# A change to a kernel

A Trainium2 kernel in raw Bass. Each change is traced through the code before it is run; then its result is given, and at the end why.

## The inputs

From the reference program:

~~~python
D_MODEL = 1024
BATCH = 1
SEQ = 256
DEPTH = 2
DEC_BATCH = 1
DEC_SEQ = 256
PAST_LEN = 128
HA = 8
D_NOPE = 64
D_ROPE = 32
D_V = 64
D_CQ = 384
D_C = 256
ROPE_BASE = 10000.0
QB = 128
MLA_SCALE = (D_NOPE + D_ROPE) ** -0.5
HB = 8
KVB = 2
GQ = HB // KVB
HD = 64
WINDOW = 128
WB = 128
WIN_SCALE = HD ** -0.5
NUM_BUCKETS = 32
MAX_DIST = 128
N_GROUPS = 4
EPG = 8
N_EXPERTS = N_GROUPS * EPG
TOP_K = 2
D_EXPERT = 256
MOE_BLK = 256
SPLITS = [D_CQ, D_CQ + D_C, D_CQ + D_C + D_ROPE,
          D_CQ + D_C + D_ROPE + HB * HD,
          D_CQ + D_C + D_ROPE + HB * HD + KVB * HD,
          D_CQ + D_C + D_ROPE + HB * HD + 2 * KVB * HD,
          D_CQ + D_C + D_ROPE + HB * HD + 2 * KVB * HD + D_MODEL]
N_IN = SPLITS[-1] + D_MODEL
EPS = 1e-6
NEG = -1e30
kernel_name = 'hybrid_mla_wingqa_hiermoe_encoder'
_drawn_inputs = setup_inputs
def setup_inputs(seed: int = 0) -> dict:
    key = jax.random.key(seed)
    ks = jax.random.split(key, 24)
    L, D, F, E = DEPTH, D_MODEL, D_EXPERT, N_EXPERTS
    def nrm(k, shape, scale):
        return jax.random.normal(k, shape, jnp.float32) * scale
    return {
        'x_prompt': nrm(ks[0], (BATCH, SEQ, D), 1.0),
        'x_sample': nrm(ks[1], (DEC_BATCH, DEC_SEQ, D), 1.0),
        'rel_bias': nrm(ks[2], (NUM_BUCKETS, HB), 0.5),
        'ln_mix': 1.0 + nrm(ks[3], (L, D), 0.02),
        'w_in': nrm(ks[4], (L, D, N_IN), D ** -0.5),
        'ln_cq': 1.0 + nrm(ks[5], (L, D_CQ), 0.02),
        'ln_ckv': 1.0 + nrm(ks[6], (L, D_C), 0.02),
        'w_uq': nrm(ks[7], (L, D_CQ, HA * (D_NOPE + D_ROPE)), D_CQ ** -0.5),
        'w_ukv': nrm(ks[8], (L, D_C, HA * (D_NOPE + D_V)), D_C ** -0.5),
        'w_oa': nrm(ks[9], (L, HA * D_V, D), (HA * D_V) ** -0.5),
        'sink': nrm(ks[10], (L, HB), 0.5),
        'w_ob': nrm(ks[11], (L, HB * HD, D), (HB * HD) ** -0.5),
        'w_out': nrm(ks[12], (L, D, D), D ** -0.5),
        'ln_ffn': 1.0 + nrm(ks[13], (L, D), 0.02),
        'w_gr': nrm(ks[14], (L, D, N_GROUPS), D ** -0.5),
        'b_gr': nrm(ks[15], (L, N_GROUPS), 0.01),
        'w_er': nrm(ks[16], (L, D, E), D ** -0.5),
        'b_er': nrm(ks[17], (L, E), 0.01),
        'w_gate': nrm(ks[18], (L, E, D, F), D ** -0.5),
        'w_up': nrm(ks[19], (L, E, D, F), D ** -0.5),
        'w_down': nrm(ks[20], (L, E, F, D), F ** -0.5),
        'ln_final': 1.0 + nrm(ks[21], (D,), 0.02),
    }
def setup_inputs(seed=0):
    import zlib
    import numpy as np
    out = dict(_drawn_inputs(seed))
    spreads = {}
    factors = {'ln_mix': 3.139,
     'ln_cq': 4.628,
     'sink': 41.064,
     'b_gr': 11.657,
     'ln_final': 20.648,
     'b_er': 3.184}
    for name, (base, spread) in spreads.items():
        noise = np.random.default_rng([zlib.crc32(name.encode()), seed]).standard_normal(out[name].shape)
        drawn = base * np.exp(spread * noise) if base else spread * noise
        out[name] = __import__('jax').numpy.asarray(drawn.astype(out[name].dtype))
    for name, factor in factors.items():
        out[name] = (out[name] * factor).astype(out[name].dtype)
    return out
~~~

## The kernel

This version passes the check below. Parts that the changes do not touch are left out, as marked.

~~~python
from contextlib import ExitStack
import numpy as np
import concourse.bass as bass
from concourse import mybir
F32 = mybir.dt.float32
F32R = mybir.dt.float32r
I32 = mybir.dt.int32
ALU = mybir.AluOpType
ACT = mybir.ActivationFunctionType
AX = mybir.AxisListType
P = 128
D = 1024
L = 2
S = 256
T = 2 * S
C = T // P
KD = D // P
H = 8
NOPE, ROPE, DV = 64, 32, 64
D_CQ, D_C = 384, 256
KVB, HD = 2, 64
N_IN = 3488
N_TOK = D_CQ + D_C + ROPE
COL_QB = N_TOK
COL_KB = COL_QB + H * HD
COL_VB = COL_KB + KVB * HD
COL_GA = COL_VB + KVB * HD
COL_GB = COL_GA + D
MLA_SCALE = (NOPE + ROPE) ** -0.5
WIN_SCALE = HD ** -0.5
WINDOW = 128
BUCKETS, MAX_DIST = 32, 128
NG, EPG = 4, 8
NE = NG * EPG
F = 256
FC = F // P
EPS = 1e-6
NEG = -1e30
BLK = 64
MAX_PASS = T // BLK
PAIRS = NE // 2
GROUPS = NE // 4
SLOT = 6144
TW = 3 * P
RING = 2 * SLOT
USED = 15
SPLITS = 5 + KD + 4
PARTS = ((D_CQ, N_TOK - D_CQ, 0), (0, D_CQ, 2304), (COL_QB, 256, 5376), (COL_QB + 256, 256, 7424), (COL_KB, 256, 9472))
# ... lines 49 to 57 left out
    half = BUCKETS // 2
# ... lines 59 to 78 left out
def encoder_kernel(nc, x_prompt, x_sample, rel_bias, w_in, ln_cq, ln_ckv, w_uq, w_ukv, w_oa,
# ... lines 80 to 82 left out
    with ctx:
        def sb(name, shape, dt=F32):
            return ctx.enter_context(nc.sbuf_tensor(name, shape, dt))
        def sem(name):
            return ctx.enter_context(nc.semaphore(name))
        bias_by_rel = nc.dram_tensor("bias_by_rel", [H, 4 * P], F32, kind="Internal").ap()
        bias_rows = nc.dram_tensor("bias_rows", [H, P, 4 * P], F32, kind="Internal").ap()
        expert_rows = nc.dram_tensor("expert_rows", [NE * BLK, D], F32, kind="Internal").ap()
        ARENA = 33800
        ring = sb("ring", [P, RING])
        ring_address = nc.sbuf_base - 4 * RING
        arena = sb("arena", [P, ARENA])
        arena_address = nc.sbuf_base - 4 * ARENA
        def place(at, n):
            return ring[:, at:at + n] if at < RING else arena[:, at - RING:at - RING + n]
        def split_place(name, at, n):
            address = ring_address + 4 * at if at < RING else arena_address + 4 * (at - RING)
            return nc.alloc_sbuf_tensor_at(name, [P, n], F32R, offset=address)[:, :]
# ... lines 101 to 117 left out
        def take(n, at=None):
            if at is None:
                at = Place.at
                Place.at += n
            return arena[:, at:at + n], at
        soft, soft_at = take(2 * 4 * 257)
        probT, _ = take(2 * 4 * P * 2)
        hT_, hT_at = take(KD * T)
        bias_, _ = take(H * TW)
        ffn_at = Place.at
        qBT_, qBT_at = take(4 * T)
        kz_, _ = take(4 * T)
        vB_, _ = take(C * P)
        cT_, cT_at = take(5 * T)
        vA_, _ = take(C * H * DV)
        qk_, qk_at = take(8 * T)
        oT_, oT_at = take(2 * 4 * T)
        wq_, wq_at = take(3 * H * P)
        wk_, _ = take(2 * H * NOPE)
        kr4_, _ = take(C * P)
        rope_rows, _ = take(T)
        end_mix = Place.at
        htok_, _ = take(C * D, at=soft_at)
        ctok_, _ = take(C * N_TOK, at=oT_at)
        gates_, _ = take(4 * T, at=soft_at)
        makings, _ = take(4 * T, at=wq_at)
        Place.at = ffn_at
        slots23, slots23_at = take(2 * SLOT)
        xsT_, _ = take(2 * KD * P)
        sel_, _ = take(2 * C * P)
        seltmp_, _ = take(C * P)
        silu_, _ = take(2 * F)
        hid_, _ = take(2 * F)
        hidT_, _ = take(2 * FC * P)
        ysb_, _ = take(2 * D, at=hT_at)
        yg_, _ = take(2 * C * D, at=slots23_at)
        route_, _ = take(1600)
        logitsT, _ = take(T)
        end_ffn = Place.at
        assert max(end_ffn, end_mix) <= ARENA, (end_ffn, end_mix)
        def split_rows(name, at):
            return split_place(name, RING + at, 8 * T).rearrange("p (k t) -> p k t", k=KD)
        hT_in = split_rows("hT_in_high", qk_at), split_rows("hT_in_low", cT_at)
        hT_gate = split_rows("hT_gate_high", qBT_at), split_rows("hT_gate_low", wq_at)
        merged = split_rows("merged_high", cT_at), split_rows("merged_low", qk_at)
        class Weights:
            def __init__(self, name, at, high_at, n, k):
                self.flat = place(at, n)
                self.raw = self.flat.rearrange("p (k n) -> p k n", k=k)
                self.flat_high = split_place(name + "_high", high_at, n)
                self.flat_low = split_place(name + "_low", at, n)
                self.high = self.flat_high.rearrange("p (k n) -> p k n", k=k)
                self.low = self.flat_low.rearrange("p (k n) -> p k n", k=k)
        in_parts = [Weights(f"w_in{i}", PARTS[i][2], RING + high, PARTS[i][1] * KD, KD)
                    for i, high in enumerate((end_ffn, soft_at, wq_at, wq_at + 2048))]
        k_part = Weights("w_k", PARTS[4][2], RING + soft_at + 3 * T * 2, KD * P, KD)
        v_raw = ring[:, PARTS[4][2] + KD * P:PARTS[4][2] + 2 * KD * P].rearrange("p (k n) -> p k n", k=KD)
        CHUNK = 2 * 4 * P + 2 * KD * P
        gate_parts = [Weights(f"w_gates{b}", CHUNK * b + 1024, 2 * CHUNK + 2048 * b, 2048, 2 * KD) for b in range(2)]
        out_parts = [Weights(f"w_out{i}", at, high, 2048, 4) for i, (at, high) in
                     enumerate(((10240, RING + hT_at), (RING + soft_at + 2048, RING + hT_at + 2048), (0, 6144), (3072, 8192)))]
        uq_raw = ring[:, 0:3 * H * 96].rearrange("p (k n) -> p k n", k=3)
        ukv_raw = ring[:, 2304:2304 + 2 * H * P].rearrange("p (k n) -> p k n", k=2)
        soft = soft.rearrange("p (n c k) -> p n c k", n=2, c=4)
        probT = probT.rearrange("p (n b k i q) -> p n b k i q", n=2, b=2, k=2, i=2)
        hT = hT_.rearrange("p (k t) -> p k t", k=KD)
        win_bias = bias_.rearrange("p (h j) -> p h j", h=H)
# ... lines 185 to 191 left out
        oT = oT_.rearrange("p (m k t) -> p m k t", m=2, k=4)
# ... lines 193 to 208 left out
        def route(at, n, w):
            v = route_[:, at:at + C * n]
            return v.rearrange("p (c n) -> p c n", c=C) if w else v
        def stat(at, n):
            return small[:, at:at + n]
# ... lines 214 to 224 left out
        valid, where, srel, wpass, low = (stat(140 + 8 * i, 8).rearrange("p (k c) -> p k c", k=2) for i in range(5))
        most, npf = stat(180, 1), stat(181, 1)
        overs = stat(184, 8)
        bank = [ctx.enter_context(nc.psum_tensor(f"bank{i}", [P, 512], F32)) for i in range(8)]
# ... lines 229 to 231 left out
        bias_ps, bias_sb, bias_out, bias_rows_out, bias_in = (
            sem("bias_ps"), sem("bias_sb"), sem("bias_out"), sem("bias_rows_out"), sem("bias_in"))
        params_in = sem("params_in")
        in_in = [sem(f"in_in{i}") for i in range(5)]
        uq_in, ukv_in = sem("uq_in"), sem("ukv_in")
        chunk_in = [sem("chunk_in0"), sem("chunk_in1")]
        out_in = [sem(f"out_in{i}") for i in range(4)]
        w_high, w_low = sem("w_high"), sem("w_low")
        hT_low_ready, hT_gate_high, hT_gate_low = sem("hT_low_ready"), sem("hT_gate_high"), sem("hT_gate_low")
        dense_used = sem("dense_used")
        wq_built, wk_built = sem("wq_built"), sem("wk_built")
        sumsq_done, root_done = sem("sumsq_done"), sem("root_done")
        h_ready, hT_ps, hT_act, hT_dve = sem("h_ready"), sem("hT_ps"), sem("hT_act"), sem("hT_dve")
# ... lines 245 to 251 left out
        o_ps, oT_done = sem("o_ps"), sem("oT_done")
# ... lines 253 to 273 left out
        HEADS = 2 * H
        NZ, NZ_OUT = 17, 9
        NZ_K = 12
        PROJ_BEFORE = {13: 10}
        PROJ_AFTER = {1: 0, 2: 1, 3: 2, 4: 3, 5: 4, 6: 5, 9: 6, 10: 7, 11: 8, 12: 9, 13: 11}
        N_PARAM = 7
        IN_ORDER = {0: 0, 1: 1, 2: 2, 4: 3, 3: 4}
        def chunk_split(j):
            return 5 + j + (j >= 4) + (j >= 5)
        def out_split(i):
            return (9, 11, 15, 16)[i]
        def z_tile(t):
            if t < 4:
                return ctok[:, t, D_CQ:N_TOK], N_TOK - D_CQ
            if t < 8:
                return ctok[:, t - 4, 0:D_CQ], D_CQ
            if t < NZ_K:
                return qBT[:, t - 8, :], T
            return vB[:, t - NZ_K - 1, :], P
        def cT_bank(t):
            return bank[t if t < 4 else t - 2]
        def z_bank(t):
            return bank[4 + t % 4]
        block = ctx.enter_context(nc.Block())
        @block.sync
        def _(sp):
# ... lines 300 to 309 left out
            with sp.Fori(0, L) as l:
                def rows(w):
                    return w[bass.ds(l, 1)].rearrange("a r n -> (a r) n")
# ... lines 313 to 315 left out
                for i, (col, n, at) in enumerate(PARTS[0:4]):
                    sp.dma_start(in_parts[i].raw, w_in_l[:, :, col:col + n]).then_inc(in_in[i], 16)
                sp.dma_start(k_part.raw, w_in_l[:, :, COL_KB:COL_VB]).then_inc(in_in[4], 16)
                sp.dma_start(v_raw, w_in_l[:, :, COL_VB:COL_GA]).then_inc(in_in[4], 16)
                for dst, src in ((ln_cq_b, ln_cq), (ln_ckv_b, ln_ckv),
                                 (b_router[:, 0:NG], b_gr), (b_router[:, NG:], b_er), (sink_b[:, :], sink)):
                    sp.dma_start(dst, src[bass.ds(l, 1)].broadcast_to([P, src.shape[1]])).then_inc(params_in, 16)
                sp.dma_start(w_router[:, :, 0:NG], rows(w_gr).rearrange("(p k) n -> p k n", k=KD)).then_inc(params_in, 16)
                sp.dma_start(w_router[:, :, NG:], rows(w_er).rearrange("(p k) n -> p k n", k=KD)).then_inc(params_in, 16)
                sp.wait_ge(dense_used, l * USED + 1)
                sp.nop(nofuse=True)
                sp.dma_start(uq_raw, rows(w_uq).rearrange("(k p) n -> p k n", p=P)).then_inc(uq_in, 16)
                sp.dma_start(gain, gains[bass.ds(l * 2 + 1, 1)].broadcast_to([P, D])).then_inc(gain_in, 16)
                sp.wait_ge(dense_used, l * USED + 2)
                sp.nop(nofuse=True)
                sp.dma_start(ukv_raw, rows(w_ukv).rearrange("(k p) n -> p k n", p=P)).then_inc(ukv_in, 16)
                def load_out(i):
                    n, k = i // 2, i % 2
                    sp.dma_start(out_parts[i].raw, rows(w_out).rearrange("(k p) n -> p k n", p=P)[:, 4 * k:4 * k + 4, n * 512:(n + 1) * 512]).then_inc(out_in[i], 16)
                sp.wait_ge(dense_used, l * USED + 5)
                sp.nop(nofuse=True)
                load_out(0)
                for j in range(KD):
                    if j == 0:
                        sp.wait_ge(dense_used, l * USED + 6)
                        sp.nop(nofuse=True)
                        sp.wait_ge(wq_built, l + 1)
# ... lines 343 to 345 left out
                    if j == 2:
                        sp.wait_ge(o_ps, l * H + H)
                        sp.nop(nofuse=True)
                        load_out(1)
                    if j >= 2:
                        sp.wait_ge(dense_used, l * USED + 5 + j)
                        sp.nop(nofuse=True)
                    cols, at = j * P, CHUNK * (j % 2)
                    for i, w in enumerate((w_oa, w_ob)):
                        sp.dma_start(ring[:, at + i * 512:at + (i + 1) * 512].rearrange("p (k n) -> p k n", k=4),
                                     rows(w).rearrange("(k p) n -> p k n", p=P)[:, :, cols:cols + P]).then_inc(chunk_in[j % 2], 16)
                    for i, c0 in enumerate((COL_GA, COL_GB)):
                        sp.dma_start(gate_parts[j % 2].raw[:, i * KD:(i + 1) * KD, :], w_in_l[:, :, c0 + cols:c0 + cols + P]).then_inc(chunk_in[j % 2], 16)
                for i in (2, 3):
                    sp.wait_ge(dense_used, l * USED + 11 + i)
                    sp.nop(nofuse=True)
                    load_out(i)
                def load_pair(e, s, used):
                    if used is not None:
                        sp.wait_ge(gate_up_used, used)
                        sp.nop(nofuse=True)
                    for i in range(2):
                        for m, w in enumerate((w_gate, w_up)):
                            src = w[bass.ds(l, 1), bass.ds(e + i, 1)].rearrange("a b (p k) f -> (a b p) (k f)", k=KD)
                            sp.dma_start(slot[s + i][:, 2048 * m:2048 * (m + 1)], src).then_inc(gate_up_in[s + i], 16)
                    if used is not None:
                        sp.wait_ge(pair_used, used + 1)
                        sp.nop(nofuse=True)
                    for i in range(2):
                        src = w_down[bass.ds(l, 1), bass.ds(e + i, 1)].rearrange("a b (k p) d -> p (a b k) d", p=P)
                        sp.dma_start(slot[s + i][:, 4096:6144].rearrange("p (k d) -> p k d", k=FC), src).then_inc(down_in[s + i], 16)
# ... lines 377 to 406 left out
        def _(pool):
# ... lines 408 to 416 left out
            with pool.Fori(0, L) as l:
# ... lines 418 to 422 left out
                for c in range(C):
                    tok = slice(c * P, (c + 1) * P)
                    pool.wait_ge(hT_act, l * 8 + c + 1)
                    pool.wait_ge(hT_dve, l * 8 + c + 1)
                    pool.tensor_tensor(hT_in[1][:, :, tok], hT[:, :, tok], hT_in[0][:, :, tok], ALU.subtract).then_inc(hT_low_ready, 1)
                with pool.If(l < 1):
                    pool.wait_ge(bias_out, 16)
                    for h in range(H):
                        pool.dma_start(bias_rows[h], bias_by_rel[h:h + 1, :].broadcast_to([P, 4 * P])).then_inc(bias_rows_out, 16)
                    pool.wait_ge(bias_rows_out, 16 * H)
                    for h in range(H):
                        band = bass.AP(bias_rows.tensor, h * P * 4 * P + P - 1, [[4 * P - 1, P], [1, TW]])
                        pool.dma_start(win_bias[:, h, :], band).then_inc(bias_in, 16)
                raw = uq_raw.rearrange("p k (h n) -> p k h n", h=H)
                pool.wait_ge(dense_used, l * USED + 4)
                pool.wait_ge(uq_in, l * 16 + 16)
                pool.nop(nofuse=True)
# ... lines 440 to 480 left out
        def _(act):
# ... lines 482 to 487 left out
            def high_part(part, loaded, count):
                act.wait_ge(loaded, count)
                act.activation(part.flat_high, part.flat, ACT.Copy).then_inc(w_high, 1)
            def norm(ns, chunk_ready, transposed=True, split=False):
                for c in range(C + 1):
                    if c < C:
                        chunk_ready(c)
                        act.activation(htok_flat[:, c, :], x[:, c, :], ACT.Square, accum_out=sumsq[:, c:c + 1])
                        act.drain()
                        act.activation(root[:, c:c + 1], sumsq[:, c:c + 1], ACT.Sqrt, bias=eps, scale=1.0 / D).then_inc(root_done, 1)
                    if transposed and c >= 1:
                        i = 2 * (c - 1)
                        act.wait_ge(hT_ps, ns * 8 + i + 1)
                        copied = act.activation(hT[:, 0:4, (c - 1) * P:c * P],
                                                bank[i % 4][:, :].rearrange("p (k t) -> p k t", k=4), ACT.Copy)
                        if split:
                            copied = act.activation(hT_in[0][:, 0:4, (c - 1) * P:c * P],
                                                    bank[i % 4][:, :].rearrange("p (k t) -> p k t", k=4), ACT.Copy)
                        copied.then_inc(hT_act, 1)
# ... lines 507 to 509 left out
            with act.Fori(0, L) as l:
                def x_ready(c):
                    act.wait_ge(x_in[c], 16)
                    act.wait_ge(layer_done, l * C + c + 1)
# ... lines 514 to 543 left out
                for t in (0, 2, 4):
                    act.wait_ge(cT_ps, l * 6 + t + 1)
                    act.activation(cT[:, t, :], cT_bank(t)[:, :], ACT.Copy).then_inc(cT_act, 1)
                def value_copy(c):
                    act.wait_ge(v_ps, l * C + c + 1)
                    act.activation(vA[:, c, :], bank[4 + c % 3][:, :], ACT.Copy).then_inc(v_done, 1)
                def high_chunk(j):
                    if j >= 2:
                        act.wait_ge(dense_used, l * USED + 5 + j)
                    high_part(gate_parts[j % 2], chunk_in[j % 2], (l * 4 + j // 2 + 1) * 64)
                def proj_copy(t):
                    j, kind = t // 3, t % 3
                    act.wait_ge(proj_ps, l * 12 + t + 1)
                    if kind == 0:
                        act.activation(kh[0:64, j % 2, 0, :], bank[7][0:64, :], ACT.Copy).then_inc(proj_act, 1)
                    elif kind == 1:
                        act.activation(qh[0:64, j % 2, 0, :], bank[7][0:64, :], ACT.Copy).then_inc(proj_act, 1)
                    else:
                        act.activation(qh[64:128, j % 2, 1, :], bank[7][64:128, :], ACT.Copy).then_inc(proj_act, 1)
                for n in range(HEADS + 3):
                    if 2 <= n < HEADS + 2:
                        m = n - 2
                        act.wait_ge(probT_ps, l * HEADS + m + 1)
                        for b in range(2):
                            act.activation(probT[:, m % 2, b].rearrange("p k i q -> p (k i q)"), bank[4 + b][:, :], ACT.Copy)
                        act.drain().then_inc(probT_done, 1)
                    if n >= 4 and n % 2 == 0:
                        m = (n - 4) // 2
                        act.wait_ge(o_ps, l * H + m + 1)
                        act.activation(oT[:, 1 - m // 4, m % 4, :], bank[6][:, :], ACT.Copy).then_inc(oT_done, 1)
                    if n > HEADS:
                        high_chunk(n - HEADS - 1)
                    if n in PROJ_BEFORE:
                        proj_copy(PROJ_BEFORE[n])
                    if n < HEADS:
                        act.wait_ge(negmax_ready, l * HEADS + n + 1)
                        if n >= 2:
                            act.wait_ge(probT_ps, l * HEADS + n - 1)
                        if n >= 4:
                            act.wait_ge(rowinv_ready, l * HEADS + n - 3)
                        for c in range(C):
                            b, i = c // 2, c % 2
# ... lines 586 to 599 left out
                for j in range(KD):
                    if 1 <= j < KD - 1:
                        high_chunk(j + 1)
                    if j == KD - 1:
                        high_part(out_parts[2], out_in[2], l * 16 + 16)
                    act.wait_ge(merge_ps, l * KD + j + 1)
                    if j >= 2:
                        act.wait_ge(merge_done, l * KD + j - 1)
                    for m in range(2):
                        g = act.activation(gates[:, j % 2, m, :], bank[4 * (j % 2) + 2 + m][:, :], ACT.Sigmoid)
                    g.then_inc(gate_done, 1)
                    if j in (2, 3):
                        act.wait_ge(hT_gate_low, l + 1)
                        high_part(out_parts[j - 2], out_in[j - 2], l * 16 + 16)
                high_part(out_parts[3], out_in[3], l * 16 + 16)
                norm(l * 2 + 1, lambda c: act.wait_ge(x_mixed, l * 8 + 5 + c))
                act.wait_ge(logitsT_ps, l + 1)
                act.activation(logitsT[0:NG + NE, :], bank[4][0:NG + NE, :], ACT.Copy).then_inc(logitsT_done, 1)
                act.wait_ge(gshift_ready, l + 1)
                act.activation(route(160, NG, 1), route(144, NG, 1), ACT.Exp)
                act.activation(ratio, low[:, 0, :], ACT.Exp).then_inc(gexp_done, 1)
                act.wait_ge(passes_ready, l + 1)
                act.nop(nofuse=True)
                n_pass = act.value_load(passes[0:1, 0:1], min_val=1, max_val=MAX_PASS)
                def copy_xs(n, done, i):
                    act.wait_ge(xs_ps, done * 2 + i + 2)
                    act.activation(xsT[:, n, 4 * i:4 * i + 4, :], bank[i][:, :].rearrange("p (k s) -> p k s", k=4), ACT.Copy).then_inc(xs_done, 1)
                with act.Fori(0, n_pass):
                    seen = act.snap(passes_before)
# ... lines 629 to 650 left out
        def _(dve):
# ... lines 652 to 658 left out
            def norm_chunk(ns, c, perm=True):
                dve.wait_ge(root_done, ns * 4 + c + 1)
                dve.reciprocal(rstd[:, c:c + 1], root[:, c:c + 1])
                dve.drain()
                src, w, dst = x[:, c, :], gain, htok_flat[:, c, :]
                if perm:
                    src, w = (v.rearrange("p (n k) -> p k n", k=KD) for v in (src, w))
                    dst = htok[:, c]
                dve.scalar_tensor_tensor(out=dst, in0=src, scalar=rstd[:, c:c + 1], in1=w,
                                         op0=ALU.mult, op1=ALU.mult).then_inc(h_ready if perm else final_ready, 1)
            def norm_evac(ns, c, split=False):
                i = 2 * c + 1
                dve.wait_ge(hT_ps, ns * 8 + i + 1)
                copied = dve.tensor_copy(hT[:, 4:8, c * P:(c + 1) * P], bank[i % 4][:, :].rearrange("p (k t) -> p k t", k=4))
                if split:
                    copied = dve.tensor_copy(hT_in[0][:, 4:8, c * P:(c + 1) * P], bank[i % 4][:, :].rearrange("p (k t) -> p k t", k=4))
                copied.then_inc(hT_dve, 1)
            def low_part(l, order, part):
                dve.wait_ge(w_high, l * SPLITS + order + 1)
                dve.tensor_tensor(part.flat_low, part.flat, part.flat_high, ALU.subtract).then_inc(w_low, 1)
            def step(ins):
                dve.drain()
                return ins
# ... lines 682 to 685 left out
            with dve.Fori(0, L) as l:
# ... lines 687 to 741 left out
                def proj_copy(t):
                    j, kind = t // 3, t % 3
                    dve.wait_ge(proj_ps, l * 12 + t + 1)
                    if kind == 0:
                        dve.tensor_copy(kh[64:128, j % 2, 1, :], bank[7][64:128, :]).then_inc(proj_dve, 1)
                    elif kind == 1:
                        dve.tensor_tensor(qh[64:128, j % 2, 0, :], bank[7][64:128, :], rope_rows[64:128, :], ALU.mult).then_inc(proj_dve, 1)
                    else:
                        dve.tensor_tensor(qh[0:64, j % 2, 1, :], bank[7][0:64, :], rope_rows[0:64, :], ALU.mult).then_inc(proj_dve, 1)
                for n in range(HEADS + 1):
                    if n >= 1:
                        m = n - 1
                        dve.wait_ge(exp_done, l * HEADS + m + 1)
                        if m >= 2:
                            dve.wait_ge(prob_ready, l * HEADS + m - 1)
                        dve.reciprocal(rowinv[:, m % 2, :], rowsum[:, m % 4, :]).then_inc(rowinv_ready, 1)
                    if n in PROJ_BEFORE:
                        proj_copy(PROJ_BEFORE[n])
                    if n < HEADS:
                        dve.wait_ge(scores_ps, l * HEADS + n + 1)
                        if n >= 2:
                            dve.wait_ge(probT_ps, l * HEADS + n - 1)
                        mx = rowmax[:, n % 2, :]
                        if n < H:
# ... lines 766 to 778 left out
                            dve.tensor_scalar(negmax[:, n % 2, :], mx, -MLA_SCALE, None, ALU.mult).then_inc(negmax_ready, 1)
                    if n in PROJ_AFTER:
                        proj_copy(PROJ_AFTER[n])
                low_part(l, chunk_split(0), gate_parts[0])
                dve.wait_ge(hT_gate_high, l * 4 + 4)
                dve.wait_ge(proj_ps, l * 12 + 12)
                dve.tensor_tensor(hT_gate[1], hT, hT_gate[0], ALU.subtract).then_inc(hT_gate_low, 1)
                low_part(l, chunk_split(1), gate_parts[1])
                for j in range(KD):
                    if 1 <= j < KD - 1:
                        low_part(l, chunk_split(j + 1), gate_parts[(j + 1) % 2])
                    if j == KD - 1:
                        low_part(l, out_split(2), out_parts[2])
                    dve.wait_ge(gate_done, l * KD + j + 1)
                    for m in range(2):
                        dve.tensor_tensor(gates[:, j % 2, m, :], gates[:, j % 2, m, :], bank[4 * (j % 2) + m][:, :], ALU.mult)
                    dve.drain()
                    both_ = gates[:, j % 2, 0, :]
                    step(dve.tensor_tensor(both_, both_, gates[:, j % 2, 1, :], ALU.add))
                    step(dve.tensor_copy(merged[0][:, j, :], both_))
                    dve.tensor_tensor(merged[1][:, j, :], both_, merged[0][:, j, :], ALU.subtract).then_inc(merge_done, 1)
                    if j in (2, 3):
                        low_part(l, out_split(j - 2), out_parts[j - 2])
                low_part(l, out_split(3), out_parts[3])
                dve.wait_ge(gain_in, l * 32 + 32)
                for o in range(8):
# ... lines 805 to 820 left out
                def wide(v, n):
                    return v.unsqueeze(2).broadcast_to([P, C, n])
                def pick(values, top, one, n):
                    step(dve.tensor_reduce(top, values, AX.X, ALU.max))
                    step(dve.tensor_tensor(one, values, wide(top, n), ALU.is_ge))
                    step(dve.scalar_tensor_tensor(out=one, in0=one, scalar=-1000.0, in1=iota[:, 0:n].unsqueeze(1).broadcast_to([P, C, n]),
                                                  op0=ALU.mult, op1=ALU.add))
                    step(dve.tensor_reduce(c1, one, AX.X, ALU.min))
                    step(dve.tensor_tensor(one, one, wide(c1, n), ALU.is_equal))
# ... lines 830 to 863 left out
                def select(n, sels_before):
                    dve.wait_ge(xs_ps, sels_before * 2 + 1)
                    io = iota.unsqueeze(1).broadcast_to([P, C, P])
                    dve.tensor_tensor(sel[:, n], io, srel[:, 0, :].unsqueeze(2).broadcast_to([P, C, P]), ALU.is_equal)
                    step(dve.tensor_tensor(seltmp, io, srel[:, 1, :].unsqueeze(2).broadcast_to([P, C, P]), ALU.is_equal))
                    dve.tensor_tensor(sel[:, n], sel[:, n], seltmp, ALU.add).then_inc(sel_ready, 1)
                    step(dve.tensor_scalar(srel, srel, -float(P), None, ALU.add))
                def combine(passes_done, done):
                    for c in range(C):
                        for k in range(2):
                            m = k * C + c
                            dve.wait_ge(yg_in[m], passes_done * 16)
                            dve.scalar_tensor_tensor(out=x[:, c, :], in0=yg[:, m, :], scalar=wpass[:, k, c:c + 1], in1=x[:, c, :],
                                                     op0=ALU.mult, op1=ALU.add).then_inc(yg_used, 1)
                            dve.drain()
                        if done is not None:
                            dve.drain().then_inc(done, 1)
# ... lines 881 to 913 left out
        def _(pe):
# ... lines 915 to 920 left out
            def mm(out, lhsT, rhs, first, last):
                return pe.matmul(out, lhsT, rhs, start=first, stop=last)
            def mm3(out, a, b, first, last):
                mm(out, a[0], b[1], first, False)
                mm(out, a[1], b[0], False, False)
                return mm(out, a[0], b[0], False, last)
            def norm_transposes(ns, c):
                for i in (2 * c, 2 * c + 1):
                    half = i % 2
                    pe.wait_ge(h_ready, ns * 4 + c + 1)
                    if i >= 4:
                        pe.wait_ge((hT_act, hT_dve)[half], ns * 4 + i // 2 - 1)
                    for k in range(4):
                        t = pe.transpose(bank[i % 4][:, k * P:(k + 1) * P], htok[:, c, 4 * half + k, :], ident)
                    t.then_inc(hT_ps, 1)
# ... lines 936 to 938 left out
            with pe.Fori(0, L) as l:
                for c in range(C):
                    norm_transposes(l * 2, c)
                for t in range(NZ):
# ... lines 943 to 968 left out
                    if t in (3, 7, 9, 11, NZ - 1):
                        pe.drain().then_inc(dense_used, 1)
                pe.wait_ge(c_ready, l + 1)
                for t in range(6):
# ... lines 973 to 978 left out
                pe.wait_ge(z_act, l * NZ_OUT + NZ_OUT)
                pe.wait_ge(z_dve, l * NZ_OUT + NZ_OUT)
                pe.wait_ge(kz_zero, l + 1)
                pe.wait_ge(bias_in, 16 * H)
                ukv = ukv_raw.rearrange("p k (h n) -> p k h n", h=H)
                def value_rows(c):
                    if c == 3:
                        pe.wait_ge(v_done, l * C + 1)
                    for k in range(2):
                        m = mm(bank[4 + c % 3][:, :], cT[:, 3 + k, c * P:(c + 1) * P], ukv[:, k, :, NOPE:NOPE + DV], k == 0, k == 1)
                    m.then_inc(v_ps, 1)
                def project(t):
                    j, kind = t // 3, t % 3
                    if t >= 1:
                        pe.wait_ge(proj_act, l * 12 + t)
                        pe.wait_ge(proj_dve, l * 12 + t)
                    if kind == 0:
                        for k in range(2):
                            m = mm(bank[7][:, :], wk[:, k, j * P:(j + 1) * P], cT[:, 3 + k, :], k == 0, k == 1)
                    else:
                        for k in range(3):
                            m = mm(bank[7][:, :], wq[:, k, 2 * j + kind - 1, :], cT[:, k, :], k == 0, k == 2)
                    m.then_inc(proj_ps, 1)
                for n in range(HEADS + 3):
# ... lines 1003 to 1055 left out
                    if n == 1:
                        value_rows(2)
                        value_rows(3)
                        pe.drain().then_inc(dense_used, 1)
                        pe.wait_ge(v_done, l * C + C)
                pe.wait_ge(oT_done, l * H + H)
                for j in range(KD):
                    half = j % 2
                    pe.wait_ge(chunk_in[half], (l * 4 + j // 2 + 1) * 64)
                    if j >= 2:
                        pe.wait_ge(merge_done, l * KD + j - 1)
                    for m in range(2):
                        at = CHUNK * half + m * 512
                        wo = ring[:, at:at + 512].rearrange("p (k n) -> p k n", k=4)
                        for k in range(4):
                            mm(bank[4 * half + m][:, :], wo[:, k, :], oT[:, m, k, :], k == 0, k == 3)
                    if j == 0:
                        pe.wait_ge(hT_gate_low, l + 1)
                    pe.wait_ge(w_low, l * SPLITS + chunk_split(j) + 1)
                    w = gate_parts[half]
                    for m in range(2):
                        for k in range(KD):
                            last = mm3(bank[4 * half + 2 + m][:, :], (w.high[:, m * KD + k, :], w.low[:, m * KD + k, :]),
                                       [h[:, k, :] for h in hT_gate], k == 0, k == KD - 1)
                    last.then_inc(merge_ps, 1)
                    pe.drain().then_inc(dense_used, 1)
                pe.wait_ge(merge_done, l * KD + KD - 1)
                def route_chunk(c):
                    pe.wait_ge(hT_act, l * 8 + 5 + c)
                    pe.wait_ge(hT_dve, l * 8 + 5 + c)
                    for k in range(KD):
                        m = mm(bank[4][0:NG + NE, c * P:(c + 1) * P], w_router[:, k, :], hT[:, k, c * P:(c + 1) * P], k == 0, k == KD - 1)
                    return m
                def out_product(i, c, first, last):
                    n, half = i // 2, i % 2
                    w = out_parts[i]
                    for k in range(4):
                        m = mm3(bank[4 * n + c][:, :], [f[:, 4 * half + k, c * P:(c + 1) * P] for f in merged],
                                (w.high[:, k, :], w.low[:, k, :]), first and k == 0, last and k == 3)
                    return m
                pe.wait_ge(w_low, l * SPLITS + out_split(0) + 1)
                for c in range(C):
                    out_product(0, c, True, False)
                pe.wait_ge(merge_done, l * KD + KD)
                pe.wait_ge(w_low, l * SPLITS + out_split(1) + 1)
                for c in range(C):
                    out_product(1, c, False, True).then_inc(out_ps, 1)
                pe.wait_ge(w_low, l * SPLITS + out_split(3) + 1)
                for c in range(C):
                    out_product(2, c, True, False)
                    out_product(3, c, False, True).then_inc(out_ps, 1)
                    if c == C - 1:
                        pe.drain().then_inc(dense_used, 1)
                    if c >= 1:
                        norm_transposes(l * 2 + 1, c - 1)
# ... lines 1111 to 1129 left out
                def gather(n, before, i):
                    if i == 0:
                        pe.wait_ge(sel_ready, before + 1)
                    pe.wait_ge(xs_done, before * 2 + i + 1)
                    for k in range(4 * i, 4 * i + 4):
                        for c in range(C):
                            m = mm(bank[i][:, (k % 4) * P:(k % 4 + 1) * P], htok[:, c, k, :], sel[:, n, c, :], c == 0, c == C - 1)
                    m.then_inc(xs_ps, 1)
# ... lines 1138 to 1176 left out
_INS = ["x_prompt", "x_sample", "rel_bias", "w_in", "ln_cq", "ln_ckv", "w_uq", "w_ukv", "w_oa", "sink",
        "w_ob", "w_out", "w_gr", "b_gr", "w_er", "b_er", "w_gate", "w_up", "w_down"]
def kernel(**inputs):
# ... lines 1180 to 1185 left out
    args = [nc.dram_tensor(n, a.shape, mybir.dt.from_np(a.dtype), kind="ExternalInput").ap() for n, a in arrays.items()]
    for n in ("y_prompt", "y_sample"):
        args.append(nc.dram_tensor(n, [1, S, D], F32, kind="ExternalOutput").ap())
# ... lines 1189 to 1192 left out
~~~

## The check

Each version is built for the chip and then run in the instruction-level simulator with its race detector on. The run must end, and the outputs must be finite and agree with the reference within bounds. A version can fail by a data race, a semaphore race, a deadlock, NaN or inf, wrong values, a read of memory that it has not written, or a refusal by the build. The simulator fills memory that was never written with NaN and refuses most reads of bytes that still belong to an earlier tile.

## Change 1, to the kernel above

~~~diff
--- before.py
+++ after.py
@@ -123,18 +123,18 @@
         soft, soft_at = take(2 * 4 * 257)
         probT, _ = take(2 * 4 * P * 2)
         hT_, hT_at = take(KD * T)
-        bias_, _ = take(H * TW)
+        bias_, bias_at = take(H * TW)
         ffn_at = Place.at
         qBT_, qBT_at = take(4 * T)
         kz_, _ = take(4 * T)
-        vB_, _ = take(C * P)
+        vB_, vB_at = take(C * P)
         cT_, cT_at = take(5 * T)
         vA_, _ = take(C * H * DV)
         qk_, qk_at = take(8 * T)
         oT_, oT_at = take(2 * 4 * T)
         wq_, wq_at = take(3 * H * P)
         wk_, _ = take(2 * H * NOPE)
-        kr4_, _ = take(C * P)
+        kr4_, kr4_at = take(C * P)
         rope_rows, _ = take(T)
         end_mix = Place.at
         htok_, _ = take(C * D, at=soft_at)
@@ -173,9 +173,12 @@
         k_part = Weights("w_k", PARTS[4][2], RING + soft_at + 3 * T * 2, KD * P, KD)
         v_raw = ring[:, PARTS[4][2] + KD * P:PARTS[4][2] + 2 * KD * P].rearrange("p (k n) -> p k n", k=KD)
         CHUNK = 2 * 4 * P + 2 * KD * P
-        gate_parts = [Weights(f"w_gates{b}", CHUNK * b + 1024, 2 * CHUNK + 2048 * b, 2048, 2 * KD) for b in range(2)]
+        chunk_parts = [Weights(f"w_chunk{b}", 2 * CHUNK * b, 2 * CHUNK * b + CHUNK, CHUNK, 8 + 2 * KD) for b in range(2)]
         out_parts = [Weights(f"w_out{i}", at, high, 2048, 4) for i, (at, high) in
-                     enumerate(((10240, RING + hT_at), (RING + soft_at + 2048, RING + hT_at + 2048), (0, 6144), (3072, 8192)))]
+                     enumerate(((RING + soft_at + 2048, RING + hT_at), (RING + hT_at + 2048, 4096), (0, 2048), (2 * CHUNK, 2 * CHUNK + 2048)))]
+        high_at = [bias_at + i * T for i in range(6)] + [kr4_at, vB_at]
+        oT_high = [[split_place(f"oT_high{m}{k}", RING + high_at[4 * m + k], T) for k in range(4)] for m in range(2)]
+        oT_low_all = split_place("oT_low", RING + oT_at, 8 * T).rearrange("p (m k t) -> p m k t", m=2, k=4)
         uq_raw = ring[:, 0:3 * H * 96].rearrange("p (k n) -> p k n", k=3)
         ukv_raw = ring[:, 2304:2304 + 2 * H * P].rearrange("p (k n) -> p k n", k=2)
         soft = soft.rearrange("p (n c k) -> p n c k", n=2, c=4)
@@ -236,6 +239,7 @@
         uq_in, ukv_in = sem("uq_in"), sem("ukv_in")
         chunk_in = [sem("chunk_in0"), sem("chunk_in1")]
         out_in = [sem(f"out_in{i}") for i in range(4)]
+        oTw_split, oT_low_ready = sem("oTw_split"), sem("oT_low_ready")
         w_high, w_low = sem("w_high"), sem("w_low")
         hT_low_ready, hT_gate_high, hT_gate_low = sem("hT_low_ready"), sem("hT_gate_high"), sem("hT_gate_low")
         dense_used = sem("dense_used")
@@ -279,9 +283,9 @@
         N_PARAM = 7
         IN_ORDER = {0: 0, 1: 1, 2: 2, 4: 3, 3: 4}
         def chunk_split(j):
-            return 5 + j + (j >= 4) + (j >= 5)
+            return 5 + j + (j >= 5)
         def out_split(i):
-            return (9, 11, 15, 16)[i]
+            return (10, 14, 15, 16)[i]
         def z_tile(t):
             if t < 4:
                 return ctok[:, t, D_CQ:N_TOK], N_TOK - D_CQ
@@ -332,9 +336,6 @@
                 def load_out(i):
                     n, k = i // 2, i % 2
                     sp.dma_start(out_parts[i].raw, rows(w_out).rearrange("(k p) n -> p k n", p=P)[:, 4 * k:4 * k + 4, n * 512:(n + 1) * 512]).then_inc(out_in[i], 16)
-                sp.wait_ge(dense_used, l * USED + 5)
-                sp.nop(nofuse=True)
-                load_out(0)
                 for j in range(KD):
                     if j == 0:
                         sp.wait_ge(dense_used, l * USED + 6)
@@ -346,16 +347,19 @@
                     if j == 2:
                         sp.wait_ge(o_ps, l * H + H)
                         sp.nop(nofuse=True)
+                        load_out(0)
+                        sp.wait_ge(hT_gate_low, l + 1)
+                        sp.nop(nofuse=True)
                         load_out(1)
                     if j >= 2:
                         sp.wait_ge(dense_used, l * USED + 5 + j)
                         sp.nop(nofuse=True)
-                    cols, at = j * P, CHUNK * (j % 2)
+                    cols = j * P
                     for i, w in enumerate((w_oa, w_ob)):
-                        sp.dma_start(ring[:, at + i * 512:at + (i + 1) * 512].rearrange("p (k n) -> p k n", k=4),
+                        sp.dma_start(chunk_parts[j % 2].raw[:, 4 * i:4 * i + 4, :],
                                      rows(w).rearrange("(k p) n -> p k n", p=P)[:, :, cols:cols + P]).then_inc(chunk_in[j % 2], 16)
                     for i, c0 in enumerate((COL_GA, COL_GB)):
-                        sp.dma_start(gate_parts[j % 2].raw[:, i * KD:(i + 1) * KD, :], w_in_l[:, :, c0 + cols:c0 + cols + P]).then_inc(chunk_in[j % 2], 16)
+                        sp.dma_start(chunk_parts[j % 2].raw[:, 8 + i * KD:8 + (i + 1) * KD, :], w_in_l[:, :, c0 + cols:c0 + cols + P]).then_inc(chunk_in[j % 2], 16)
                 for i in (2, 3):
                     sp.wait_ge(dense_used, l * USED + 11 + i)
                     sp.nop(nofuse=True)
@@ -430,9 +434,9 @@
                     for h in range(H):
                         pool.dma_start(bias_rows[h], bias_by_rel[h:h + 1, :].broadcast_to([P, 4 * P])).then_inc(bias_rows_out, 16)
                     pool.wait_ge(bias_rows_out, 16 * H)
-                    for h in range(H):
-                        band = bass.AP(bias_rows.tensor, h * P * 4 * P + P - 1, [[4 * P - 1, P], [1, TW]])
-                        pool.dma_start(win_bias[:, h, :], band).then_inc(bias_in, 16)
+                for h in range(H):
+                    band = bass.AP(bias_rows.tensor, h * P * 4 * P + P - 1, [[4 * P - 1, P], [1, TW]])
+                    pool.dma_start(win_bias[:, h, :], band).then_inc(bias_in, 16)
                 raw = uq_raw.rearrange("p k (h n) -> p k h n", h=H)
                 pool.wait_ge(dense_used, l * USED + 4)
                 pool.wait_ge(uq_in, l * 16 + 16)
@@ -550,7 +554,7 @@
                 def high_chunk(j):
                     if j >= 2:
                         act.wait_ge(dense_used, l * USED + 5 + j)
-                    high_part(gate_parts[j % 2], chunk_in[j % 2], (l * 4 + j // 2 + 1) * 64)
+                    high_part(chunk_parts[j % 2], chunk_in[j % 2], (l * 4 + j // 2 + 1) * 64)
                 def proj_copy(t):
                     j, kind = t // 3, t % 3
                     act.wait_ge(proj_ps, l * 12 + t + 1)
@@ -561,6 +565,8 @@
                     else:
                         act.activation(qh[64:128, j % 2, 1, :], bank[7][64:128, :], ACT.Copy).then_inc(proj_act, 1)
                 for n in range(HEADS + 3):
+                    if n == HEADS:
+                        high_chunk(0)
                     if 2 <= n < HEADS + 2:
                         m = n - 2
                         act.wait_ge(probT_ps, l * HEADS + m + 1)
@@ -570,9 +576,15 @@
                     if n >= 4 and n % 2 == 0:
                         m = (n - 4) // 2
                         act.wait_ge(o_ps, l * H + m + 1)
-                        act.activation(oT[:, 1 - m // 4, m % 4, :], bank[6][:, :], ACT.Copy).then_inc(oT_done, 1)
-                    if n > HEADS:
-                        high_chunk(n - HEADS - 1)
+                        act.activation(oT[:, 1 - m // 4, m % 4, :], bank[6][:, :], ACT.Copy)
+                        if m >= 4:
+                            act.activation(oT_high[0][m - 4], bank[6][:, :], ACT.Copy)
+                        act.drain().then_inc(oT_done, 1)
+                    if H + 2 <= n < H + 6:
+                        m = n - H - 2
+                        act.activation(oT_high[1][m], oT[:, 1, m, :], ACT.Copy).then_inc(oTw_split, 1)
+                    if n == HEADS + 2:
+                        high_chunk(1)
                     if n in PROJ_BEFORE:
                         proj_copy(PROJ_BEFORE[n])
                     if n < HEADS:
@@ -600,17 +612,19 @@
                 for j in range(KD):
                     if 1 <= j < KD - 1:
                         high_chunk(j + 1)
-                    if j == KD - 1:
-                        high_part(out_parts[2], out_in[2], l * 16 + 16)
                     act.wait_ge(merge_ps, l * KD + j + 1)
                     if j >= 2:
                         act.wait_ge(merge_done, l * KD + j - 1)
                     for m in range(2):
                         g = act.activation(gates[:, j % 2, m, :], bank[4 * (j % 2) + 2 + m][:, :], ACT.Sigmoid)
                     g.then_inc(gate_done, 1)
-                    if j in (2, 3):
+                    if j == 3:
                         act.wait_ge(hT_gate_low, l + 1)
-                        high_part(out_parts[j - 2], out_in[j - 2], l * 16 + 16)
+                        high_part(out_parts[0], out_in[0], l * 16 + 16)
+                    if j == KD - 2:
+                        act.wait_ge(dense_used, l * USED + 13)
+                        high_part(out_parts[1], out_in[1], l * 16 + 16)
+                        high_part(out_parts[2], out_in[2], l * 16 + 16)
                 high_part(out_parts[3], out_in[3], l * 16 + 16)
                 norm(l * 2 + 1, lambda c: act.wait_ge(x_mixed, l * 8 + 5 + c))
                 act.wait_ge(logitsT_ps, l + 1)
@@ -748,7 +762,16 @@
                         dve.tensor_tensor(qh[64:128, j % 2, 0, :], bank[7][64:128, :], rope_rows[64:128, :], ALU.mult).then_inc(proj_dve, 1)
                     else:
                         dve.tensor_tensor(qh[0:64, j % 2, 1, :], bank[7][0:64, :], rope_rows[0:64, :], ALU.mult).then_inc(proj_dve, 1)
+                def low_output(m):
+                    if m < 4:
+                        dve.wait_ge(oTw_split, l * 4 + m + 1)
+                    else:
+                        dve.wait_ge(oT_done, l * H + m + 1)
+                    dve.tensor_tensor(oT_low_all[:, 1 - m // 4, m % 4, :], oT[:, 1 - m // 4, m % 4, :], oT_high[1 - m // 4][m % 4],
+                                      ALU.subtract).then_inc(oT_low_ready, 1)
                 for n in range(HEADS + 1):
+                    if H + 3 <= n < H + 7:
+                        low_output(n - H - 3)
                     if n >= 1:
                         m = n - 1
                         dve.wait_ge(exp_done, l * HEADS + m + 1)
@@ -779,16 +802,16 @@
                             dve.tensor_scalar(negmax[:, n % 2, :], mx, -MLA_SCALE, None, ALU.mult).then_inc(negmax_ready, 1)
                     if n in PROJ_AFTER:
                         proj_copy(PROJ_AFTER[n])
-                low_part(l, chunk_split(0), gate_parts[0])
                 dve.wait_ge(hT_gate_high, l * 4 + 4)
                 dve.wait_ge(proj_ps, l * 12 + 12)
                 dve.tensor_tensor(hT_gate[1], hT, hT_gate[0], ALU.subtract).then_inc(hT_gate_low, 1)
-                low_part(l, chunk_split(1), gate_parts[1])
+                low_part(l, chunk_split(0), chunk_parts[0])
+                for m in range(4, 8):
+                    low_output(m)
+                low_part(l, chunk_split(1), chunk_parts[1])
                 for j in range(KD):
                     if 1 <= j < KD - 1:
-                        low_part(l, chunk_split(j + 1), gate_parts[(j + 1) % 2])
-                    if j == KD - 1:
-                        low_part(l, out_split(2), out_parts[2])
+                        low_part(l, chunk_split(j + 1), chunk_parts[(j + 1) % 2])
                     dve.wait_ge(gate_done, l * KD + j + 1)
                     for m in range(2):
                         dve.tensor_tensor(gates[:, j % 2, m, :], gates[:, j % 2, m, :], bank[4 * (j % 2) + m][:, :], ALU.mult)
@@ -797,8 +820,11 @@
                     step(dve.tensor_tensor(both_, both_, gates[:, j % 2, 1, :], ALU.add))
                     step(dve.tensor_copy(merged[0][:, j, :], both_))
                     dve.tensor_tensor(merged[1][:, j, :], both_, merged[0][:, j, :], ALU.subtract).then_inc(merge_done, 1)
-                    if j in (2, 3):
-                        low_part(l, out_split(j - 2), out_parts[j - 2])
+                    if j == 3:
+                        low_part(l, out_split(0), out_parts[0])
+                    if j == KD - 2:
+                        low_part(l, out_split(1), out_parts[1])
+                        low_part(l, out_split(2), out_parts[2])
                 low_part(l, out_split(3), out_parts[3])
                 dve.wait_ge(gain_in, l * 32 + 32)
                 for o in range(8):
@@ -979,7 +1005,7 @@
                 pe.wait_ge(z_act, l * NZ_OUT + NZ_OUT)
                 pe.wait_ge(z_dve, l * NZ_OUT + NZ_OUT)
                 pe.wait_ge(kz_zero, l + 1)
-                pe.wait_ge(bias_in, 16 * H)
+                pe.wait_ge(bias_in, (l + 1) * (16 * H))
                 ukv = ukv_raw.rearrange("p k (h n) -> p k h n", h=H)
                 def value_rows(c):
                     if c == 3:
@@ -1064,19 +1090,20 @@
                     pe.wait_ge(chunk_in[half], (l * 4 + j // 2 + 1) * 64)
                     if j >= 2:
                         pe.wait_ge(merge_done, l * KD + j - 1)
-                    for m in range(2):
-                        at = CHUNK * half + m * 512
-                        wo = ring[:, at:at + 512].rearrange("p (k n) -> p k n", k=4)
-                        for k in range(4):
-                            mm(bank[4 * half + m][:, :], wo[:, k, :], oT[:, m, k, :], k == 0, k == 3)
                     if j == 0:
                         pe.wait_ge(hT_gate_low, l + 1)
                     pe.wait_ge(w_low, l * SPLITS + chunk_split(j) + 1)
-                    w = gate_parts[half]
+                    w = chunk_parts[half]
                     for m in range(2):
                         for k in range(KD):
-                            last = mm3(bank[4 * half + 2 + m][:, :], (w.high[:, m * KD + k, :], w.low[:, m * KD + k, :]),
-                                       [h[:, k, :] for h in hT_gate], k == 0, k == KD - 1)
+                            i = 8 + m * KD + k
+                            mm3(bank[4 * half + 2 + m][:, :], (w.high[:, i, :], w.low[:, i, :]), [h[:, k, :] for h in hT_gate], k == 0, k == KD - 1)
+                    if j == 0:
+                        pe.wait_ge(oT_low_ready, l * H + H)
+                    for m in range(2):
+                        for k in range(4):
+                            i = 4 * m + k
+                            last = mm3(bank[4 * half + m][:, :], (w.high[:, i, :], w.low[:, i, :]), (oT_high[m][k], oT_low_all[:, m, k, :]), k == 0, k == 3)
                     last.then_inc(merge_ps, 1)
                     pe.drain().then_inc(dense_used, 1)
                 pe.wait_ge(merge_done, l * KD + KD - 1)
~~~

### Trace

1. Hunks in order.
 - Names `bias_at`, `vB_at`, `kr4_at` are exposed.
 - `gate_parts` becomes `chunk_parts` (3072 columns, k=24). `out_parts` move. `oT_high` and `oT_low_all` are new views.
 - Semaphores `oTw_split` and `oT_low_ready` are added, and the split indices change.
 - SP: `load_out(0)` moves to j == 2, `load_out(1)` waits on `hT_gate_low`, and chunk DMAs target the new views.
 - Pool: the bias band DMAs leave the `If`.
 - ACT: `high_chunk` moves, `oT_high` copies are added, and the out splits move.
 - DVE: `low_output` is added and the splits are reordered.
 - PE: the bias wait scales with l. The w_oa/w_ob products become `mm3`, after the gate products.

2. Arena addresses. soft 0..2056, probT ..4104, hT ..8200, bias ..11272, qBT ..13320, kz ..15368, vB ..15880, cT ..18440, vA ..20488, qk ..24584, oT ..28680, wq ..31752, wk ..32776, kr4 ..33288, rope ..33800. That equals ARENA, so the start is 0 and there is no growth. `high_at` is 8200 + 512i for i = 0..5, ending at 11272, then 32776 and 15368. Each `oT_high` tile is 512 columns and fits its host.

3. Do later tiles overlap `oT_high`? `hT_gate` is 11272..15368 and 28680..32776. `merged` is 15880..19976 and 20488..24584. They stop or start exactly at vB and kr4. `makings` ends at 30728. No overlap during the merge. The layer-1 `in_parts[0]` high (end_ffn 30792, up to 33096) touches kr4, but layer-1 x depends on every layer-0 merge.

4. Are the hosts dead at the first write? ACT writes `oT_high[1][0]` (8200+2048) at n=10, after `o_ps` for m=3, meaning heads 6 and 7. Those are the last window heads, so the scores and bias reads are over; ACT also passed `negmax_ready` for n=9. vB is overwritten at n=13 and its last reader produced `o_ps` m=3. kr4 is overwritten at n=12. Its builders and readers are left out, but the name and size match the sixth transpose tile, which precedes the heads. `oT_high[0]` begins at n=12.

5. Bias must then be restored for layer 1. The band DMAs run every layer: 8×16 = 128 per trip, and PE waits 128, then 256. The DRAM rows were finished by `bias_rows_out` in layer 0. Could the layer-1 DMA land before PE has read layer-0 `oT_high`? Pool's four preceding subtracts wait for layer-1 `hT_act`/`hT_dve`, which follow `layer_done`, x, `merge_done` and the PE merge. The waits sit on Pool compute instructions ahead of the DMA. Pool's queue is FIFO, and Pool also took part in the layer-0 FFN in left-out lines. The layer-1 increments likewise follow PE's layer-0 wait, so no ambiguous count appears.

6. Same-engine reads. ACT writes `oT[:, 1, m]` at n = 4, 6, 8, 10, each now followed by `act.drain()`. The copies to `oT_high[1]` come at n = 10..13, so the n=13 read of m=3 is drained. For m ≥ 4 both copies precede the drain that raises `oT_done`, so bank 6 is not released early.

7. DVE `low_output(0..3)` sits at n = 11..14 and needs `oTw_split` from ACT n = 10..13. Does this deadlock? DVE at n=11 next waits for `exp_done` of head 10, which ACT produces later in its own n=10 trip. The new wait is weaker, and the same holds at 14 against 13. The in-place write replaces oT only after ACT's read. `oT_low_ready` gains 4+4 = 8 per layer, matching `l * H + H`. The wait is `l * 4 + m + 1`, with four increments a layer.

8. Ring. Chunk 0 has low 0..3072 and high 3072..6144. Chunk 1 has 6144..9216 and 9216..12288. The first load follows `dense_used` 6 and `wq_built`; lines 343 to 345 are left out. The old chunk 1 at 3072..6144 already lay over ukv, so that gate served the same bytes. The w_in parts are finished at `dense_used` 5. For j=2, SP and ACT both wait for 7, which is PE's drain after j=0. For j=7 they wait for 12, after j=5.

9. Split order. ACT: five in parts, chunk0 5, chunk1 6, chunk2 7, chunk3 8, chunk4 9, out0 10, chunk5 11, chunk6 12, chunk7 13, out1 14, out2 15, out3 16. `chunk_split(4)` = 9, `chunk_split(5)` = 11, `chunk_split(7)` = 13, and `out_split` is (10, 14, 15, 16). DVE issues the same order and the total is 17 = SPLITS.

10. Out parts.
 - out0 low is 2048..4096, over probT and eight soft columns, loaded after `o_ps` reaches 8; gates end at 2048. Its high is 4104..6152, after `hT_gate_low`.
 - out1 low is 6152..8200, loaded after `hT_gate_low`. Its high is ring 4096..6144, after `dense_used` 13 (chunk 6 done).
 - out2 is 0..2048 and 2048..4096, also after 13.
 - out3 is 6144..8192 and 8192..10240, loaded after 14, which is j=7's drain.
 The second norm's hT and htok writes cover out0 and out1, but chunk 0 needs x_mixed 5, hence an `out_ps` later than out_product(1). The FFN slot loads are in left-out lines. A gate at 14 suffices for slot1's down area and oT_high, and the out bytes need 15 as before.

11. Can the moved waits form a cycle? SP at j=2 waits for `hT_gate_low`, which DVE raises right after the heads without needing chunk 2. ACT's `high_chunk(0)` at n=16 needs only SP's j=0 load. ACT at j=6 waits for 13, and PE reaches it because chunk 6's split came at j=5. out2 is loaded after chunk 7, whose gate is 12. PE j=7 needs chunk 7's low, done at the start of DVE j=6. No cycle.

12. PE banks. At j=0 banks 2 and 3 are now written first. They held scores, and `oT_done` 8 follows all exps. Banks 4 to 7 at j=1 follow `oT_done` and `hT_gate_low`. `merge_ps` now rides the final oT product, and PE matmuls complete in order, so both gate and value banks are finished. Each bank has one start at k=0 and one group. Operands are 128×128 and 128×512 float32r on both sides. i = 4m+k pairs w_oa with `oT_high[0]` and w_ob with `oT_high[1]`, matching `1 - m // 4`. The three products of `mm3` give high and low cross terms.

13. Weighing. No fault was met. The riskiest access is the reuse of the bias table for `oT_high`, closed by the per-layer band reload and `pe.wait_ge(bias_in, (l + 1) * (16 * H))`, with `o_ps` guarding the overwrite. The remaining doubt lies in left-out kr4 and slot-load lines. The forecast is a pass.

Verdict before the run: it passes the check (chance of passing: 84 in 100).

### Result

The version passed the check.

## Why change 1 passed

A near version failed with a data race:

~~~text
RaceCondition: Single-core race (core 0)
WRITE(arena) without proper synchronization with prior op READ(w_out2_low_74) which is PE instruction #1426, but this WRITE is only synchronized with PE instructions through #1425.
Prior Instruction I-4339 :  PE Matmult out=[dt.float32@bank6_set:[[512, 128], [1, 512]]] in=[dt.float32r@w_out2_low_74_set:[[2048, 128], [1, 512]], dt.float32r@merged_high_53_set+256:[[4096, 128], [1, 128]]] start_tensor_calc=True stop_tensor_calc=False tile_size=(128, 128) tile_position=(0, 0) 
[cut]
~~~

From that version to this one (the hunks that bear on the fault; 6 others are left out):

~~~diff
--- before.py
+++ after.py
@@ -176,5 +176,5 @@
         chunk_parts = [Weights(f"w_chunk{b}", 2 * CHUNK * b, 2 * CHUNK * b + CHUNK, CHUNK, 8 + 2 * KD) for b in range(2)]
         out_parts = [Weights(f"w_out{i}", at, high, 2048, 4) for i, (at, high) in
-                     enumerate(((0, 2048), (RING + soft_at + 2048, RING + hT_at), (RING + hT_at + 2048, 4096), (2 * CHUNK, 2 * CHUNK + 2048)))]
+                     enumerate(((RING + soft_at + 2048, RING + hT_at), (RING + hT_at + 2048, 4096), (0, 2048), (2 * CHUNK, 2 * CHUNK + 2048)))]
         high_at = [bias_at + i * T for i in range(6)] + [kr4_at, vB_at]
         oT_high = [[split_place(f"oT_high{m}{k}", RING + high_at[4 * m + k], T) for k in range(4)] for m in range(2)]
~~~

The tightest reuse is the upper half of hT, arena 6152..8200, where `out_parts` puts a low operand. In the second norm `norm_evac` writes `hT[:, 4:8, ...]` there for chunk c once `hT_ps` rises, and PE issues `norm_transposes(l * 2 + 1, c - 1)` inside the loop that runs `out_product(2, c, ...)`.

The near version gave those bytes to part 2, entry `(RING + hT_at + 2048, 4096)`. Chunk 0 is transposed after the products for c = 1, while c = 2 and c = 3 still read `w_out2_low`. The message names a PE read of `w_out2_low_74` into bank6, which is `4 * n + c` with c = 2, at #1426, and an arena write ordered only through #1425. The writer is not named; likely it is DVE's `norm_evac` for chunk 0.

Here part 1 holds those bytes. All four `out_product(1, c, False, True)` calls come before the loop with the transposes, and the Trainium skill's TensorE page says matmuls complete in program order, so `hT_ps` covers every reader. Part 2 sits in the ring at 0 and 2048, which this norm does not write. The deciding rule, that a write must be ordered after every earlier read of its bytes, comes from the message; the placement comes from the code.

On a chip. No chip run of this version is shown, and a pass in the simulator leaves that open.

The trace in hindsight. The forecast was right. Step 10 decided it: "chunk 0 needs x_mixed 5, hence an out_ps later than out_product(1)" covers both parts kept in the arena, 2048..4096 with 4104..6152, and 6152..8200. It did not spell out that the transposes are interleaved with `out_product(2, ...)`, and step 13 ranked the bias table as riskier. Steps 4, 5, 8 and 10 leaned on left-out lines for kr4, the Pool FFN work, the first chunk load and the slot loads. The pass settles those doubts for the simulator only.

When weight parts are reassigned to bytes that a following pipelined norm overwrites, check that the last matmul reading each part, for every token chunk, precedes the matmul or transpose whose increment releases the overwrite.
